# A change to a kernel

A Trainium2 kernel in raw Bass. Each change is traced through the code before it is run; then its result is given, and at the end why.

## The inputs

From the reference program:

~~~python
D_MODEL = 1024
BATCH = 1
SEQ = 1024
DEPTH = 1
DEC_BATCH = 8
DEC_SEQ = 1
PAST_LEN = 8192
PAGE_SIZE = 128
CONV_DIM = D_MODEL // 2
CONV_GROUPS = 8
CONV_WIDTH = 3
N_HEADS = 8
V_HEAD_DIM = (D_MODEL - CONV_DIM) // N_HEADS
QK_NOPE_DIM = 64
QK_ROPE_DIM = 32
Q_RANK = 384
KV_RANK = 256
MIX_DIM = CONV_DIM + N_HEADS * V_HEAD_DIM
IN_DIM = 3 * CONV_DIM + Q_RANK + KV_RANK + QK_ROPE_DIM
D_FF = -(-8 * D_MODEL // 768) * 256
ROPE_THETA = 10000.0
Q_BLOCK = 128
LN_EPS = 1e-5
RMS_EPS = 1e-6
ALPHA = (2 * DEPTH) ** 0.25
BETA = (8 * DEPTH) ** -0.25
SM_SCALE = (QK_NOPE_DIM + QK_ROPE_DIM) ** -0.5
NEG_INF = -1e30
kernel_name = 'hymba_conv_mla_deepnorm_adaln_step'
_drawn_inputs = setup_inputs
def setup_inputs(seed: int = 0) -> dict:
    key = jax.random.key(seed)
    ks = jax.random.split(key, 26)
    f32 = jnp.float32
    n_pages = PAST_LEN // PAGE_SIZE
    n_phys = (5 * DEC_BATCH * n_pages) // 4
    def nrm(k, shape, s):
        return jax.random.normal(k, shape, f32) * s
    page_table = jax.random.permutation(ks[5], n_phys)[:DEC_BATCH * n_pages].reshape(DEC_BATCH, n_pages).astype(jnp.int32)
    return {
        'x_prompt': nrm(ks[0], (BATCH, SEQ, D_MODEL), 1.0),
        'x_sample': nrm(ks[1], (DEC_BATCH, DEC_SEQ, D_MODEL), 1.0),
        'cache_latent': nrm(ks[2], (DEPTH, n_phys, PAGE_SIZE, KV_RANK), 1.0),
        'cache_k_rope': nrm(ks[3], (DEPTH, n_phys, PAGE_SIZE, QK_ROPE_DIM), 1.0),
        'state_conv': nrm(ks[4], (DEPTH, DEC_BATCH, CONV_WIDTH - 1, CONV_DIM), 1.0),
        'page_table': page_table,
        'c_prompt': nrm(ks[6], (BATCH, D_MODEL), 1.0),
        'c_sample': nrm(ks[7], (DEC_BATCH, D_MODEL), 1.0),
        'w_ada': nrm(ks[8], (DEPTH, D_MODEL, 6 * D_MODEL), 0.1 * D_MODEL ** -0.5),
        'b_ada': nrm(ks[9], (DEPTH, 6 * D_MODEL), 0.01),
        'w_in': nrm(ks[10], (DEPTH, D_MODEL, IN_DIM), D_MODEL ** -0.5),
        'conv_w': nrm(ks[11], (DEPTH, CONV_WIDTH, CONV_DIM), CONV_WIDTH ** -0.5),
        'g_q': 1.0 + nrm(ks[12], (DEPTH, Q_RANK), 0.02),
        'g_kv': 1.0 + nrm(ks[13], (DEPTH, KV_RANK), 0.02),
        'w_uq': nrm(ks[14], (DEPTH, Q_RANK, N_HEADS, QK_NOPE_DIM + QK_ROPE_DIM), Q_RANK ** -0.5),
        'w_uk': nrm(ks[15], (DEPTH, KV_RANK, N_HEADS, QK_NOPE_DIM), KV_RANK ** -0.5),
        'w_uv': nrm(ks[16], (DEPTH, KV_RANK, N_HEADS, V_HEAD_DIM), KV_RANK ** -0.5),
        'w_o': nrm(ks[17], (DEPTH, MIX_DIM, D_MODEL), BETA * MIX_DIM ** -0.5),
        'ln1_g': 1.0 + nrm(ks[18], (DEPTH, D_MODEL), 0.02),
        'ln1_b': nrm(ks[19], (DEPTH, D_MODEL), 0.01),
        'w_gate': nrm(ks[20], (DEPTH, D_MODEL, D_FF), D_MODEL ** -0.5),
        'w_up': nrm(ks[21], (DEPTH, D_MODEL, D_FF), D_MODEL ** -0.5),
        'w_down': nrm(ks[22], (DEPTH, D_FF, D_MODEL), BETA * D_FF ** -0.5),
        'ln2_g': 1.0 + nrm(ks[23], (DEPTH, D_MODEL), 0.02),
        'ln2_b': nrm(ks[24], (DEPTH, D_MODEL), 0.01),
    }
def setup_inputs(seed=0):
    import zlib
    import numpy as np
    out = dict(_drawn_inputs(seed))
    spreads = {}
    factors = {'cache_latent': 8.0,
     'cache_k_rope': 8.0,
     'g_q': 8.0,
     'g_kv': 2.703,
     'ln1_g': 2.79,
     'ln1_b': 5.432,
     'ln2_g': 2.904,
     'ln2_b': 5.696}
    for name, (base, spread) in spreads.items():
        noise = np.random.default_rng([zlib.crc32(name.encode()), seed]).standard_normal(out[name].shape)
        drawn = base * np.exp(spread * noise) if base else spread * noise
        out[name] = __import__('jax').numpy.asarray(drawn.astype(out[name].dtype))
    for name, factor in factors.items():
        out[name] = (out[name] * factor).astype(out[name].dtype)
    return out
~~~

## The kernel

This version passes the check below. Parts that the changes do not touch are left out, as marked.

~~~python
from contextlib import ExitStack
import concourse.bass as bass
from concourse import mybir
F32 = mybir.dt.float32
F32R = mybir.dt.float32r
I32 = mybir.dt.int32
U32 = mybir.dt.uint32
ALU = mybir.AluOpType
ACT = mybir.ActivationFunctionType
AX_X = mybir.AxisListType.X
P = 128
D = 1024
KD = D // P
SEQ = 1024
NS = 8
TT = SEQ + NS
CONV = 512
KC = CONV // P
H = 8
NOPE, ROPE, HD, VD = 64, 32, 96, 64
QR, KVR = 384, 256
# ... lines 22 to 24 left out
PAST = 8192
NPG = PAST // PAGE
NAT = QR + KVR + ROPE
# ... lines 28 to 33 left out
    def __init__(self, eng, sem, base=0):
        self.eng, self.sem, self.base, self.n = eng, sem, base, 0
# ... lines 36 to 46 left out
class Core:
    def __init__(self, nc, ctx):
        self.nc, self.ctx = nc, ctx
        self.stage_sems = []
        self.ps = ctx.enter_context(nc.psum_tensor("ps", [P, 8, 512], F32))
        self.ident = self.sb("ident", [P, P])
        self.modT = self.sb("modT", [P, 6 * KD, NS + 1])
        self.attn_sT = self.sb("attn_sT", [P, KC, NS])
    def sb(self, name, shape, dt=F32):
        return self.ctx.enter_context(self.nc.sbuf_tensor(name, shape, dt))
    def sem(self, name):
        self.stage_sems.append(self.nc.alloc_semaphore(name=name))
        return self.stage_sems[-1]
    def lasting_sem(self, name):
        return self.ctx.enter_context(self.nc.semaphore(name))
# ... lines 62 to 68 left out
TOK = 16
NGR = NS * PAST // (P * TOK)
GPS = NGR // NS
PARTS = 4
OW = KVR + 2
# ... lines 74 to 79 stand in the diff
    LOADS.append(("group", _g))
    if _g % 3 == 2 and FIRST + AHEAD + _g // 3 < FIRST + LATER:
        LOADS.append(("chunk", FIRST + AHEAD + _g // 3))
PLACE = {item: u for u, item in enumerate(LOADS)}
def phase_sample(core, io, S):
    nc = core.nc
    with ExitStack() as scope:
        def sb(name, shape, dt=F32):
            return scope.enter_context(nc.sbuf_tensor(name, shape, dt))
        sem = core.sem
        ps, ident, modT = core.ps, core.ident, core.modT
        ring = sb("ring", [P, RING, TOK * KVR])
        kraw = sb("kr_raw", [P, RING, TOK, ROPE])
        turned_rows = sb("rows_T", [P, 2 * TOK * (KVR + ROPE)])
        n0, n1, n2 = KD * NAT, KD * NAT + KQ * H * HD, KD * NAT + KQ * H * HD + KV * H * NOPE
        w_nat = turned_rows[:, 0:n0].rearrange("p (k n) -> p k n", n=NAT)
# ... lines 96 to 143 left out
        c_in, b_in, x_in, wn_in, wq_in, small_in = (sem(n) for n in (
# ... lines 145 to 147 left out
        lat_in = [sem(f"lat_in{j}") for j in range(RING)]
        kraw_in = [sem(f"kraw_in{j}") for j in range(RING)]
        row_out, ada_turned, padded, gather_set = sem("row_out"), sem("ada_turned"), sem("padded"), sem("gather_set")
        ada_sum, mod_out, ident_ok, idx_ok = sem("ada_sum"), sem("mod_out"), S["ident_ok"], sem("idx_ok")
        act1, pe1, dve1, out1 = sem("act1"), sem("pe1"), sem("dve1"), sem("out1")
        dve1_order, kn_read = sem("dve1_order"), sem("kn_read")
        turned, scored, s_out, summed, weighed, pT_clear = (sem(n) for n in (
            "rows_turned", "scored", "s_out", "s_summed", "weighed", "pT_clear"))
# ... lines 156 to 159 left out
        w_in_nat = io["w_in"][0].rearrange("(k p) n -> p k n", p=P)[:, :, 3 * CONV:]
# ... lines 161 to 168 left out
                                             "cqT", "latT", "q", "qT", "q_lat", "q_set"])}
        SLOTS = NGR + 6
# ... lines 171 to 177 stand in the diff
            return buffer("group", g).rearrange("p (i d) -> p i d", d=KVR)
        def wait_free(eng, kind, n):
            u = PLACE[kind, n]
            if u >= RING:
                used, m = LOADS[u - RING]
                eng.wait_ge(ada_sum if used == "chunk" else weighed, m + 1)
        def chunk_at(t):
            n = FIRST + AHEAD + (t - 5) // 3
# ... lines 186 to 191 stand in the diff
            return ps[:, PTURN if n == FIRST else MOD, 0:36]
        def mod_row(n):
            return 1 + n % 2 if n <= FIRST else MOD
        with nc.Block() as block:
            @block.sync
            def _(sp):
# ... lines 198 to 200 left out
                def store(s):
# ... lines 202 to 205 left out
                    stored_at = S["last_stored"] if s == NS - 1 else o_free[s % 2]
# ... lines 207 to 213 left out
                sp.dma_start(w_nat, w_in_nat).then_inc(wn_in, 16)
# ... lines 215 to 220 left out
                sp.dma_start(io["new_latent_sample"].rearrange("l b s r -> (l b s) r"), lat_s[:]).then_inc(out1, 16)
                sp.dma_start(io["new_k_rope_sample"].rearrange("l b s r -> (l b s) r"), kr_s[:]).then_inc(out1, 16)
                stored = 0
                for n in range(FIRST + AHEAD, FIRST + LATER):
                    while 3 * (n - FIRST - AHEAD) + 1 > GPS * stored + 9:
                        store(stored)
                        stored += 1
# ... lines 228 to 237 stand in the diff
                sp.wait_ge(o_free[1], 64 * (NS // 2))
            @block.gpsimd
            def _(pool):
                for g in range(PAGE // TOK):
                    pool.dma_start(S["pt"][g::PAGE // TOK, :].rearrange("q (s j) -> q s j", j=GPS),
                                   io["page_table"].rearrange("s (q j) -> q s j", j=GPS)).then_inc(S["pt_in"], 16)
                pool.iota(S["row"][:], [[0, 1]], base=0, channel_multiplier=1).then_inc(S["row_ok"], 1)
# ... lines 245 to 248 left out
                def join(s):
# ... lines 250 to 253 left out
                    for f in range(1, GPS):
                        part = o_all[:, s % 2, f]
                        pool.tensor_scalar(part, part, e4[:, s % 2, f:f + 1], None, ALU.mult).then_inc(merging, 1)
                        pool.wait_ge(merging, (2 * GPS - 2) * s + 2 * f)
                        last = pool.tensor_tensor(acc, acc, part, ALU.add)
# ... lines 259 to 263 left out
                for g in range(NGR):
                    wait_free(pool, "group", g)
                    if g >= RING:
                        pool.wait_ge(weighed, g - RING + 1)
                    ap = idx[:, g:g + 1].bitcast(U32)
                    pool.indirect_dma_start(buffer("group", g), None, lat_rows_d,
                                            bass.IndirectOffsetOnAxis(ap=ap, axis=0),
                                            bounds_check=n_rows - 1).then_inc(lat_in[g % RING], 16)
                    pool.indirect_dma_start(kraw[:, g % RING].rearrange("p i d -> p (i d)"), None, kr_rows_d,
                                            bass.IndirectOffsetOnAxis(ap=ap, axis=0),
                                            bounds_check=n_rows - 1).then_inc(kraw_in[g % RING], 16)
                    if g % GPS == 3 and g > 2 * GPS:
                        join(g // GPS - 2)
# ... lines 277 to 282 stand in the diff
                act.dma_start(cs[:], io["rope_sample"].partition_broadcast(NS)).then_inc(small_in, 16)
                act.wait_ge(c_in, 32)
                act.activation(csil, crow, ACT.Silu).then_inc(act1, 1)
                def row(n):
                    act.wait_ge(ada_sum, n + 1)
                    wait(act, ada_turned, n - 1)
                    act.activation(mod_part[:, n % 2], ps[:, mod_row(n), :], ACT.Copy).then_inc(row_out, 1)
# ... lines 290 to 292 left out
                act.activation(nat_part[:, 0:QR], ps[:, 3, 0:QR], ACT.Copy)
                act.activation(nat_part[:, QR:], ps[:, 4, 0:NAT - QR], ACT.Copy).then_inc(act1, 1)
# ... lines 295 to 301 left out
                for t in range(SLOTS):
                    g = t - 3
                    if 0 <= g < NGR:
                        act.wait_ge(weighed, g + 1)
                        act.activation(o_all[:, g // GPS % 2, g % GPS, 0:KVR], ps[:, PO, 0:KVR], ACT.Copy).then_inc(o_out, 1)
# ... lines 307 to 324 left out
                    for half in range(2):
                        g = t - 1
                        if 0 <= g < NGR:
                            act.wait_ge(scored, g + 1)
                            wait(act, summed, g)
                            act.activation(s_sb[:, 2 * half:2 * half + 2], ps[:, 2 * half:2 * half + 2, :], ACT.Copy).then_inc(s_out, 1)
                        g = t - 2
                        if half == 0 and 0 <= g < NGR:
                            act.wait_ge(p_turned, g + 1)
                            wait(act, weighed, g - 1)
                            if g == 0:
                                act.wait_ge(pT_clear, 1)
# ... lines 337 to 342 stand in the diff
                pe.wait_ge(act1, A["silu_c"])
                for k in range(KD):
# ... lines 345 to 347 left out
                pe.wait_ge(x_in, 16)
# ... lines 349 to 381 left out
                pe.wait_ge(wn_in, 16)
# ... lines 383 to 392 left out
                pe.matmul(ps[0:NS, 4, 0:NAT - QR], gather4[:, 0:NS], nat_part[:, QR:], start=True, stop=True).then_inc(pe1, 1)
# ... lines 394 to 471 left out
                def weigh(g):
# ... lines 473 to 478 left out
                    last.then_inc(weighed, 1)
# ... lines 480 to 495 left out
            def _(dve):
# ... lines 497 to 501 left out
                dve.wait_ge(S["pt_in"], 16 * (PAGE // TOK))
                dve.wait_ge(S["row_ok"], 1)
                order.mark(dve.tensor_scalar(S["row"][:], S["row"][:], PAGE // TOK - 1, None, ALU.bitwise_and))
                order.then(dve.tensor_scalar(S["idx"][:], S["pt"][:], PAGE // TOK, None, ALU.mult))
                dve.tensor_tensor(S["idx"][:], S["idx"][:], S["row"][:].to_broadcast([P, NGR]), ALU.add).then_inc(idx_ok, 1)
# ... lines 507 to 564 left out
                def turn_keys(g):
                    dve.wait_ge(kraw_in[g % RING], 16 * (g // RING + 1))
                    dve.transpose(krT[:, g % 2].rearrange("p i n -> p (i n)"),
                                  kraw[:, g % RING].rearrange("p i d -> p (i d)")).then_inc(turned, 1)
# ... lines 569 to 600 left out
                for t in range(SLOTS):
                    if 1 <= t < NGR:
                        dve.wait_ge(lat_in[t % RING], 16 * (t // RING + 1))
# ... lines 604 to 612 left out
                    if 1 <= t < NGR:
                        turn_rows(t, 2)
                    if 1 <= t < NGR:
# ... lines 616 to 629 left out
                        dve.wait_ge(mx_out, GPS * (s + 1))
                        dve.tensor_reduce(o_row[:, s % 2, KVR + 1:], m4[:, s % 2], AX_X, ALU.min).then_inc(top_out, 1)
# ... lines 632 to 637 stand in the diff
                dve.wait_ge(o_out, NGR)
                step.then(dve.tensor_scalar(final, parts[:, 0], e4[:, (NS - 1) % 2, 0:1], None, ALU.mult))
                for f in range(1, GPS):
                    last = dve.scalar_tensor_tensor(final, parts[:, f], e4[:, (NS - 1) % 2, f:f + 1], final, ALU.mult, ALU.add)
# ... lines 642 to 647 stand in the diff
        self.rows_in, self.top_out, self.e_out, self.normed, self.turned, self.oT_out, self.valued, self.done = (
            core.lasting_sem("join_" + n) for n in ("rows_in", "top", "e", "normed", "turned", "oT", "valued", "done"))
        self.order = core.lasting_sem("join_order")
# ... lines 651 to 705 left out
def phase_input(core, io, M):
    nc = core.nc
    ps, ident, modT, U, Mc = core.ps, core.ident, core.modT, M["U"], M["Mc"]
    sem = core.sem
    NT = SEQ // P
    HALF = KD // 2
    with ExitStack() as scope:
        def sb(name, shape, dt=F32):
            return scope.enter_context(nc.sbuf_tensor(name, shape, dt))
        def over(*tiles):
            with ExitStack() as inner:
                return [inner.enter_context(nc.sbuf_tensor(name, shape, dt)) for name, shape, dt in tiles]
        join = M["join"]
        (u32,) = over(("x_held", [P, 2 * D], F32), ("wn_held", [P, 2 * NAT], F32), ("u32", [P, 512], F32))[2:]
        (w_uv,) = over(("w_uv_s", [P, KV, H * VD], F32))
        whl_odd, raw = over(("wc_odd", [P, 2, KD, P], F32R), ("wc_raw", [P, 2, HALF, P], F32))
        ahead = M["ahead"]
        x_nat = ahead["x_nat"]
        hold_x = sb("input_x", [P, 2 * D + 2 * NAT + 512])
# ... lines 725 to 727 left out
        cn, gq, gkv, cs, sq = over(("cn", [P, 2, NAT], F32), ("gq", [P, QR], F32), ("gkv", [P, KVR], F32),
                                   ("cs", [P, NT, ROPE], F32), ("sq", [P, QR], F32))
        state, cw, x_s = over(("state", [2 * NS, CONV], F32), ("cw", [3, CONV], F32), ("x_s", [NS * KD, P], F32))
        hy, ci, o32 = sb("conv_hy", [P, TT]), sb("conv_in", [P, 2 + TT]), sb("conv_o", [P, 2, 384])
        whl_first = M["Mc_flat"][:, KD * NAT:KD * NAT + 2 * KD * P].rearrange("p (a k n) -> p a k n", a=2, k=KD)
        u_s = sb("u_s2", [P, KD, NS])
        stat = sb("stat", [P, 2, 6])
        kin = sb("kin", [P, ROPE])
# ... lines 736 to 744 stand in the diff
        turned, t_hi, t_lo, shifted, order_s, st_turned = (sem(n) for n in (
            "nb_turned", "nb_hi", "nb_lo", "nb_shifted", "nb_order", "nb_state"))
# ... lines 747 to 749 left out
        wc_hi, wc_lo, summed, read, gated, o_hi, o_lo, corder = (sem(n) for n in (
            "wc_hi", "wc_lo", "wc_summed", "wc_read", "wc_gated", "wc_ohi", "wc_olo", "wc_order"))
        w_nat, cqT, latT, krT = M["w_nat"], M["cqT"], M["latT"], M["krT"]
        stT, cwT, kept = M["stateT"], M["convT"], M["conv_kept"]
        M["first"] = first = FirstHeads(core, ahead)
        M["conv_read"], M["conv_done"] = (read, 2 * 3 * KC), (o_lo, 3 * KC)
        FIRST_AT = {2: 0, 3: 1, 4: 2, 5: 3, 7: 4}
        x_d = io["x_prompt"][0].rearrange("(t p) n -> t p n", p=P)
        w_d = io["w_in"][0].rearrange("(k p) n -> k p n", p=P)
        wc_d = io["w_in"][0].rearrange("(f k p) n -> f p k n", p=P, k=HALF)
        lat_d = io["new_latent_prompt"][0, 0].rearrange("(t p) r -> t p r", p=P)
        kr_d = io["new_k_rope_prompt"][0, 0].rearrange("(t p) r -> t p r", p=P)
        XB, TB = 6, 4
# ... lines 763 to 773 stand in the diff
            else:
                eng.wait_ge(x_in[t % 2], 16 * (t // 2))
# ... lines 776 to 783 left out
        with nc.Block() as block:
            @block.sync
            def _(sp):
                def load_x(t):
                    wait(sp, x_turned, 2 * (t - 1))
# ... lines 789 to 800 stand in the diff
                sp.dma_start(gq[:], io["g_q"][0].partition_broadcast(P)).then_inc(norm_in, 16)
                sp.dma_start(gkv[:], io["g_kv"][0].partition_broadcast(P)).then_inc(norm_in, 16)
# ... lines 803 to 807 left out
                for t in range(NT):
# ... lines 809 to 813 left out
                    if t == 5:
                        sp.wait_ge(x_turned, 2 * NT)
# ... lines 816 to 831 left out
            def _(pe):
                def turn_x(t):
                    wait_x(pe, t)
                    for h in range(2):
                        wait(pe, x_scaled, 2 * (t - 1) + h + 1)
# ... lines 837 to 839 left out
                        last.then_inc(x_turned, 1)
# ... lines 841 to 851 left out
                def project(t):
                    pe.wait_ge(u_lo, 2 * t + 2)
                    wait(pe, normed, t - 1)
# ... lines 855 to 862 stand in the diff
                                                 start=n == 0, stop=n == 3 * KD - 1)
                                n += 1
                    last.then_inc(projected, 1)
                def convolve(u):
# ... lines 867 to 875 left out
                    for k in range(KD):
                        for w, x in split_passes([whl(n)[:, hl, k] for hl in range(2)], [U[:, hl, k, t0:t0 + tn] for hl in range(2)]):
# ... lines 878 to 883 left out
                for c in range(KC):
# ... lines 885 to 894 left out
                pe.wait_ge(u_lo, 2 * NT)
# ... lines 896 to 906 left out
            def _(act):
# ... lines 908 to 916 stand in the diff
                    act.activation(latT[:, 0, :, token_cols(t)], ps[:, TB + 1, 0:KVR].rearrange("p (k n) -> p k n", n=P), ACT.Copy).then_inc(t_hi, 1)
                def split_hi(j):
# ... lines 919 to 921 left out
                        act.wait_ge(join.done, 2)
# ... lines 923 to 932 stand in the diff
                    b = 2 * (t % 2)
# ... lines 934 to 951 left out
                for n in range(NC):
# ... lines 953 to 960 left out
                    if n % 3 == 0:
                        for c, (t0, tn) in enumerate(CH):
# ... lines 963 to 965 left out
                            act.activation(hy[:, t0:t0 + tn], ps[:, u % 6, 0:tn], ACT.Copy).then_inc(read, 1)
                    if n % 3 == 2:
                        for c, (t0, tn) in enumerate(CH):
                            v = 3 * (n // 3) + c
                            act.wait_ge(gated, v + 1)
                            act.activation(Mc[:, 0, n // 3, t0:t0 + tn], o32[:, v % 2, 0:tn], ACT.Copy).then_inc(o_hi, 1)
            @block.gpsimd
            def _(pool):
                for n in range(2 * NT):
                    t, h = n // 2, n % 2
                    at = U[:, :, 4 * h:4 * h + 4, token_cols(t)]
                    pool.wait_ge(u_hi, n + 1)
                    pool.tensor_tensor(at[:, 1], u32[:].rearrange("p (k n) -> p k n", n=P), at[:, 0].bitcast(F32), ALU.subtract).then_inc(u_lo, 1)
# ... lines 979 to 981 left out
            def _(dve):
                order = Order(dve, order_s)
                usorder = Order(dve, us_order)
                def modulate(t, h):
# ... lines 986 to 989 left out
                    dve.wait_ge(x_turned, n + 1)
                    wait(dve, u_lo, n)
# ... lines 992 to 1000 stand in the diff
                    order.mark(dve.tensor_copy(krT[ROPE * 2:ROPE * 3, 0, tok], ps[0:ROPE, TB + 1, 256:384]))
                    order.mark(dve.tensor_tensor(cqT[:, 1, :, tok], ps[:, TB, 0:QR].rearrange("p (k n) -> p k n", n=P),
                                                 cqT[:, 0, :, tok].bitcast(F32), ALU.subtract))
                    order.then(dve.tensor_tensor(latT[:, 1, :, tok], ps[:, TB + 1, 0:KVR].rearrange("p (k n) -> p k n", n=P),
                                                 latT[:, 0, :, tok].bitcast(F32), ALU.subtract))
                    dve.tensor_tensor(krT[ROPE * 2:ROPE * 3, 1, tok], ps[0:ROPE, TB + 1, 256:384],
                                      krT[ROPE * 2:ROPE * 3, 0, tok].bitcast(F32), ALU.subtract).then_inc(t_lo, 1)
                def split_lo(j):
                    n, f = halves[j]
                    dve.wait_ge(wc_hi, j + 1)
# ... lines 1011 to 1020 stand in the diff
                order.mark(dve.tensor_copy(stT[:].rearrange("p c s j -> p (c s j)"), ps[:, TB, 0:64]))
# ... lines 1022 to 1027 left out
                usorder.mark(dve.tensor_tensor(U[:, 1, :, SEQ:], u_s[:], U[:, 0, :, SEQ:].bitcast(F32), ALU.subtract))
# ... lines 1029 to 1070 left out
                for n in range(NC):
# ... lines 1072 to 1091 left out
                    if n % 3 == 2:
                        for c, (t0, tn) in enumerate(CH):
# ... lines 1094 to 1100 left out
                            dve.tensor_tensor(Mc[:, 1, k, t0:t0 + tn], o32[:, v % 2, 0:tn],
                                              Mc[:, 0, k, t0:t0 + tn].bitcast(F32), ALU.subtract).then_inc(o_lo, 1)
                dve.wait_ge(o_lo, 3 * KC)
class FirstHeads:
# ... lines 1105 to 1128 left out
    def split_hi(self, act, j):
        if j < 3:
            act.wait_ge(self.qk_in, 16 * 7)
            act.activation(self.parts[j][0][:, 0], self.parts[j][1], ACT.Copy).then_inc(self.hi, 1)
        else:
            act.wait_ge(self.v_in[j - 3], 16)
            act.activation(self.uv[:, 0, j - 3], self.v_raw[:], ACT.Copy).then_inc(self.hi, 1)
    def split_lo(self, dve, j):
        dve.wait_ge(self.hi, j + 1)
        if j < 3:
            w, raw = self.parts[j]
            dve.tensor_tensor(w[:, 1], raw, w[:, 0].bitcast(F32), ALU.subtract).then_inc(self.lo, 1)
        else:
            dve.tensor_tensor(self.uv[:, 1, j - 3], self.v_raw[:], self.uv[:, 0, j - 3].bitcast(F32), ALU.subtract).then_inc(self.lo, 1)
# ... lines 1143 to 1148 left out
def phase_prompt_attention(core, io, M):
    nc = core.nc
    ps, ident = core.ps, core.ident
    sem = core.sem
    cqT, latT, krT, Ma = M["cqT"], M["latT"], M["krT"], M["Ma"]
    NT = SEQ // P
    input_sems = core.taken_sems()
    with ExitStack() as scope:
        def sb(name, shape, dt=F32):
            return scope.enter_context(nc.sbuf_tensor(name, shape, dt))
# ... lines 1159 to 1174 left out
        M["attention_done"] = (a_lo_last := sem("pa_a_lo"), NU // 4)
# ... lines 1176 to 1190 left out
        turned, pt_act, pt_dve, weighed = (sem("pa_" + n) for n in ("turned", "pt_act", "pt_dve", "weighed"))
# ... lines 1192 to 1234 left out
        with nc.Block() as block:
# ... lines 1236 to 1256 left out
            def _(pool):
                def rotary(item):
                    kind, g, c, bank = item
# ... lines 1260 to 1263 left out
                    pool.tensor_tensor(at[:, 1], r1[NOPE:HD], at[:, 0].bitcast(F32), ALU.subtract).then_inc(r_lo, 1)
                def out_lo(k):
# ... lines 1266 to 1269 left out
                    pool.tensor_tensor(at[:, 1], o32[:], at[:, 0].bitcast(F32), ALU.subtract).then_inc(a_lo, 1)
# ... lines 1271 to 1290 left out
            def _(act):
                def split_q(j):
# ... lines 1293 to 1295 left out
                    act.activation(uq2[:, j % 2, 0], uq_raw, ACT.Copy).then_inc(uq_hi, 1)
                def split_k(i):
# ... lines 1298 to 1300 left out
                    act.activation(uk2[:, 0], uk, ACT.Copy).then_inc(uk_hi, 1)
                def item_hi(item):
                    kind, i, c, bank = item
# ... lines 1304 to 1312 left out
                    if kind == "v":
                        act.activation(V[:, c, :], ps[:, bank, :], ACT.Copy).then_inc(v_out, 1)
                def rotary_hi(item):
                    kind, g, c, bank = item
                    act.wait_ge(r_sum, count(item))
                    act.activation(QT[NOPE:HD, g % 2, 0, c * 512:(c + 1) * 512], r1[NOPE:HD], ACT.Copy).then_inc(r_hi, 1)
# ... lines 1319 to 1325 left out
                def copy_turned(u):
                    for b in OF_UNIT[u]:
                        k0, n = BATCHES[b][1:]
                        if BY_ACT[b]:
                            act.wait_ge(turned, b + 1)
                            wait(act, weighed, u // 2 - 1)
# ... lines 1332 to 1377 left out
            def _(pe):
# ... lines 1379 to 1387 left out
                def project(item):
                    kind, i, c, bank = item
# ... lines 1390 to 1484 left out
            def _(dve):
# ... lines 1486 to 1492 left out
                def item_first(item):
                    kind, i, c, bank = item
# ... lines 1495 to 1503 left out
                def item_second(item):
                    kind, i, c, bank = item
# ... lines 1506 to 1511 left out
                def key_low(item, hh):
                    kind, i, c, bank = item
# ... lines 1514 to 1573 left out
        self.core, self.banks, self.x_rows = core, banks, x_rows
# ... lines 1575 to 1584 left out
        self.gb_in, self.x_in, self.turned = s("gb_in"), [s(f"x_in{j}") for j in range(nb)], s("turned")
# ... lines 1586 to 1682 left out
        self.w_in = [core.lasting_sem("head_in0"), core.lasting_sem("head_in1")]
# ... lines 1684 to 1709 left out
def phase_output_ffn(core, io, M):
    nc = core.nc
    ps, ident, modT = core.ps, core.ident, core.modT
    sem = core.sem
    X, Xh, head = M["X"], M["Xh"], M["head"]
# ... lines 1715 to 1717 left out
    with ExitStack() as outer:
        def f32(scope, name, shape, dt=F32):
            return scope.enter_context(nc.sbuf_tensor(name, shape, dt))
# ... lines 1721 to 1749 left out
        back, u_order, u_32, u_hi, u_lo = (sem("u2_" + n) for n in ("back", "order", "32", "hi", "lo"))
# ... lines 1751 to 1782 left out
        with nc.Block() as block:
# ... lines 1784 to 1850 left out
            def _(pe):
# ... lines 1852 to 1938 left out
                for p, (s, c) in enumerate(START):
                    if p == 0:
                        pe.wait_ge(gu_lo, 2)
                        pe.wait_ge(u_lo, 6)
                    elif p == 1:
                        pe.wait_ge(u_lo, 12)
# ... lines 1945 to 1948 left out
                    if p == 4:
                        pe.wait_ge(u_lo, 18)
# ... lines 1951 to 1990 left out
            def _(act):
                def split_hi(m):
                    act.wait_ge(w_in_s[m % 2], 16 * ((m - HEAD) // 2 + 1))
                    act.activation(wo[:, m, 0], wo_raw[:, m % 2], ACT.Copy).then_inc(w_hi, 1)
                def event(what, t):
# ... lines 1996 to 1998 left out
                    elif t < 8:
                        act.wait_ge(summed, 8 * (t // 3 + 1))
                        for h in range(2):
                            act.wait_ge(u_32, 2 * t + h + 1)
                            act.activation(Xh[h][:, 0, :, t * P:(t + 1) * P], four(t, h), ACT.Copy).then_inc(u_hi, 1)
                def split_gu(s, passes):
                    act.wait_ge(gu_in[s], 32 * passes)
                    for j in range(2):
                        act.activation(w[:, s, j, 0], raw[:, s, j], ACT.Copy).then_inc(gu_hi, 1)
                def split_d(s):
                    act.activation(wd[:, s, 0], raw_d[:, s], ACT.Copy).then_inc(d_hi, 1)
                def hidden(at, b, s, c, before, reused=None):
# ... lines 2011 to 2018 left out
                    act.activation(hid[:, s, 0, t0:t0 + tn], h32[:, b, 0:tn], ACT.Copy).then_inc(h_hi, 1)
# ... lines 2020 to 2107 left out
            def _(dve):
                order, order_u = Order(dve, us_order), Order(dve, u_order)
                def event(what, t):
# ... lines 2111 to 2113 left out
                    elif t < 8:
# ... lines 2115 to 2118 left out
                        for h in range(2):
                            dve.wait_ge(u_hi, 2 * t + h + 1)
                            dve.tensor_tensor(Xh[h][:, 1, :, t * P:(t + 1) * P], four(t, h),
                                              Xh[h][:, 0, :, t * P:(t + 1) * P].bitcast(F32), ALU.subtract).then_inc(u_lo, 1)
                    else:
                        for h in range(2):
                            dve.wait_ge(back, 2 * t + h + 1)
                            part = us[:, 4 * h:4 * h + 4]
# ... lines 2127 to 2130 left out
                            dve.tensor_tensor(Xh[h][:, 1, :, SEQ:], part, Xh[h][:, 0, :, SEQ:].bitcast(F32),
                                              ALU.subtract).then_inc(u_lo, 1)
                def split_lo(s, n):
                    for j in range(2):
                        dve.wait_ge(gu_hi, n * 2 + j + 1)
                        dve.tensor_tensor(w[:, s, j, 1], raw[:, s, j], w[:, s, j, 0].bitcast(F32), ALU.subtract).then_inc(gu_lo, 1)
                def split_d(s, n):
                    dve.wait_ge(d_hi, n + 1)
                    dve.tensor_tensor(wd[:, s, 1], raw_d[:, s], wd[:, s, 0].bitcast(F32), ALU.subtract).then_inc(d_lo, 1)
                def hidden(at, b, s, c, before):
# ... lines 2141 to 2147 left out
                    dve.tensor_tensor(hid[:, s, 1, t0:t0 + tn], h32[:, b, 0:tn],
                                      hid[:, s, 0, t0:t0 + tn].bitcast(F32), ALU.subtract).then_inc(h_lo, 1)
# ... lines 2150 to 2167 left out
                for m in range(HEAD, KD):
                    dve.wait_ge(w_hi, m - HEAD + 1)
                    dve.tensor_tensor(wo[:, m, 1], wo_raw[:, m % 2], wo[:, m, 0].bitcast(F32), ALU.subtract).then_inc(w_lo, 1)
# ... lines 2171 to 2196 left out
                dve.wait_ge(u_lo, 18)
# ... lines 2198 to 2236 left out
def build(nc, io):
    with ExitStack() as ctx:
        core = Core(nc, ctx)
# ... lines 2240 to 2246 stand in the diff
                below.enter_context(nc.sbuf_tensor(name + "_below", [P, cols], F32))
            ahead["x_nat"] = below.enter_context(nc.sbuf_tensor("x_nat", [P, 2, D], F32))
            ahead["wn_raw"] = below.enter_context(nc.sbuf_tensor("wn_raw", [P, 2, NAT], F32))
        decode_scope = ExitStack()
        with decode_scope:
            def sb(name, shape, dt=F32):
                return decode_scope.enter_context(nc.sbuf_tensor(name, shape, dt))
            S = dict(new_token, ahead=ahead, kr_s=sb("kr_s", [NS, ROPE]),
                     q32=sb("q_lat32", [P, NS, 8, 32]), zk=sb("q_rope32", [P, NS, 32]),
                     pt=sb("pt", [P, NGR], I32), row=sb("row", [P, 1], I32), idx=sb("idx", [P, NGR], I32),
                     pt_in=core.lasting_sem("pt_in"), row_ok=core.lasting_sem("row_ok"), ident_ok=core.lasting_sem("ident_ok"))
            phase_sample(core, io, S)
            core.end_stage()
        prompt(core, io, new_token, ahead)
def prompt(core, io, new_token, ahead):
# ... lines 2262 to 2280 stand in the diff
    with ExitStack() as scope:
        def sb(name, shape, dt=F32):
            return scope.enter_context(nc.sbuf_tensor(name, shape, dt))
        M["head"] = OutputHead(core)
        M["cqT"], M["latT"] = sb("cqT_hl", [P, 2, KQ, SEQ], F32R), sb("latT_hl", [P, 2, KV, SEQ], F32R)
        with ExitStack() as inner:
            M["U"] = inner.enter_context(nc.sbuf_tensor("U", [P, 2, KD, TT], F32R))
            M["stateT"] = inner.enter_context(nc.sbuf_tensor("stateT", [P, KC, NS, 2], F32))
            M["convT"] = inner.enter_context(nc.sbuf_tensor("convT", [P, KC, 3], F32))
            with ExitStack() as join_scope:
                M["join"] = DecodeJoin(core, join_scope, new_token)
                phase_input(core, io, M)
        phase_prompt_attention(core, io, M)
    phase_output_ffn(core, io, M)
# ... lines 2295 to 2299 left out
_INS = ['x_prompt', 'x_sample', 'cache_latent', 'cache_k_rope', 'state_conv', 'page_table', 'c_prompt', 'c_sample',
        'w_ada', 'b_ada', 'w_in', 'conv_w', 'g_q', 'g_kv', 'w_uq', 'w_uk', 'w_uv', 'w_o', 'ln1_g', 'ln1_b',
        'w_gate', 'w_up', 'w_down', 'ln2_g', 'ln2_b']
_OUTS = [('y_prompt', (1, SEQ, D)), ('y_sample', (NS, 1, D)), ('new_latent_prompt', (1, 1, SEQ, KVR)),
         ('new_k_rope_prompt', (1, 1, SEQ, ROPE)), ('new_conv_prompt', (1, 1, 2, CONV)),
# ... lines 2305 to 2316 left out
    arrays, io = {}, {}
    for name, a in given.items():
        arrays[f"in_{name}"] = a
        io[name] = nc.dram_tensor(f"in_{name}", a.shape, mybir.dt.from_np(a.dtype), kind="ExternalInput").ap()
    for name, shape in _OUTS:
        io[name] = nc.dram_tensor(f"out_{name}", shape, F32, kind="ExternalOutput").ap()
# ... lines 2323 to 2325 left out
~~~

## The check

Each version is built for the chip and then run in the instruction-level simulator with its race detector on. The run must end, and the outputs must be finite and agree with the reference within bounds. A version can fail by a data race, a semaphore race, a deadlock, NaN or inf, wrong values, a read of memory that it has not written, or a refusal by the build. The simulator fills memory that was never written with NaN and refuses most reads of bytes that still belong to an earlier tile. The race detector takes semaphore waits and drains, with what follows from them, as order. Queue order serves between TensorE's matmuls and transposes, except in the row-tile case below; on another engine it does not order a compute instruction's write after an earlier compute instruction's read, whatever the distance. It also counts as data races, when nothing orders them, two engines on one PSUM bank and 32-partition quadrant, reads included; two matmuls from different row tiles of one tiling mode into one bank and quadrant; and two Pool instructions in which different Q7 cores both read or both write the same 16 partitions, the cores being counted from each operand's start partition. A wait on an engine's compute instruction covers its earlier compute instructions. Most reads of SBUF or PSUM bytes last written under another tensor's name are refused, padding included.

## Change 1, to the kernel above

~~~diff
--- before.py
+++ after.py
@@ -74,6 +74,7 @@
 RING = 6
 FIRST, LATER = 4, 8
 AHEAD = 1
+LAST_SLOTS = 4
 CHUNK_SEMS = 8
 LOADS = [("chunk", n) for n in range(FIRST + AHEAD)]
 for _g in range(NGR):
@@ -171,7 +172,7 @@
         def row_of(s):
             return o_row[:, s % 2]
         def buffer(kind, n):
-            return ring[:, PLACE[kind, n] % RING]
+            return ring[:, (PLACE[kind, n] + LAST_SLOTS) % RING]
         def chunk(n):
             return buffer("chunk", n).rearrange("p (k c) -> p k c", c=512)
         def rows_of(g):
@@ -186,6 +187,11 @@
             return n if t >= 5 and t % 3 == 2 and n < FIRST + LATER else None
         def wait_chunk(eng, n):
             eng.wait_ge(ada_in[n % CHUNK_SEMS], 16 * (n // CHUNK_SEMS + 1))
+        ahead = S["ahead"]
+        def ahead_raw(k):
+            if k < 2:
+                return ahead["wn_raw"][:, k]
+            return ahead["wn_in_Mc"][:, k - 2] if k < 6 else ahead["wn_in_Ma"][:, k - 6]
         def sums_of(n):
             if n < FIRST:
                 return ps[:, 0, 0:36]
@@ -228,10 +234,12 @@
                     load_chunk(n)
                 for s in range(stored, NS - 1):
                     store(s)
-                ahead = S["ahead"]
                 for t in range(2):
                     sp.dma_start(ahead["x_nat"][:, t], io["x_prompt"][0, t * P:(t + 1) * P, :]).then_inc(ahead["x_in"][t], 16)
                     sp.dma_start(ahead["wn_raw"][:, t], io["w_in"][0, t * P:(t + 1) * P, 3 * CONV:]).then_inc(ahead["wn_in"][t], 16)
+                for k in range(2, KD):
+                    sp.wait_ge(weighed, NGR - 4 if k < 6 else NGR - 2)
+                    sp.dma_start(ahead_raw(k), io["w_in"][0, k * P:(k + 1) * P, 3 * CONV:]).then_inc(ahead["wn_in"][2 if k < 6 else 3], 16)
                 store(NS - 1)
                 sp.wait_ge(out1, 32)
                 sp.wait_ge(o_free[0], 64 * (NS // 2 + 1))
@@ -277,6 +285,9 @@
                 join(NS - 2)
             @block.scalar
             def _(act):
+                def ahead_hi(k):
+                    act.wait_ge(ahead["wn_in"][k if k < 2 else 2 if k < 6 else 3], 16 if k < 2 else 64 if k < 6 else 32)
+                    act.activation(ahead["w_nat"][0][:, k], ahead_raw(k), ACT.Copy).then_inc(ahead["wn_hi"], 1)
                 act.dma_start(xs[:], io["x_sample"].rearrange("b s d -> (b s) d")).then_inc(x_in, 16)
                 act.dma_start(g_q[:], io["g_q"][0].partition_broadcast(NS)).then_inc(small_in, 16)
                 act.dma_start(g_kv[:], io["g_kv"][0].partition_broadcast(NS)).then_inc(small_in, 16)
@@ -337,6 +348,13 @@
                             act.activation(pT[:, g % 2, :, :, 0:H],
                                            ps[:, PTURN, :].rearrange("p (i c h) -> p i c h", i=4, c=4)[:, :, :, 0:H],
                                            ACT.Copy).then_inc(pT_out, 1)
+                    if t == NGR + 1:
+                        act.wait_ge(out1, 32)
+                        act.wait_ge(weighed, NGR - 3)
+                        for k in range(KD // 2):
+                            ahead_hi(k)
+                for k in range(KD // 2, KD):
+                    ahead_hi(k)
             @block.tensor
             def _(pe):
                 pe.wait_ge(ident_ok, 2)
@@ -632,6 +650,12 @@
                 dve.wait_ge(mod_out, FIRST + LATER)
                 order.mark(dve.tensor_scalar(modT[:, 2 * KD:3 * KD], modT[:, 2 * KD:3 * KD], 1.0, None, ALU.add))
                 order.then(dve.tensor_scalar(modT[:, 4 * KD:], modT[:, 4 * KD:], 1.0, None, ALU.add))
+                def ahead_lo(k):
+                    dve.wait_ge(ahead["wn_hi"], k + 1)
+                    dve.tensor_tensor(ahead["w_nat"][1][:, k], ahead_raw(k), ahead["w_nat"][0][:, k].bitcast(F32), ALU.subtract)\
+                       .then_inc(ahead["wn_lo"], 1)
+                for k in range(KD // 2):
+                    ahead_lo(k)
                 final, parts = row_of(NS - 1)[:, 0:KVR + 1], o_all[:, (NS - 1) % 2]
                 step = Order(dve, last_order)
                 dve.wait_ge(e_out, NS)
@@ -642,6 +666,9 @@
                     if f < GPS - 1:
                         step.then(last)
                 last.then_inc(merged_last, 1)
+                for k in range(KD // 2, KD):
+                    ahead_lo(k)
+                dve.wait_ge(ahead["wn_lo"], KD)
 class DecodeJoin:
     def __init__(self, core, scope, S):
         self.core, self.lat_s, self.s_new, self.last_stored = core, S["lat_s"], S["s_new"], S["last_stored"]
@@ -736,9 +763,7 @@
         t1 = sb("rt1", [P, 2, 16])
         t2 = sb("rt2", [P, 2, 16])
         x_in, small_in, norm_in = [sem("pi_x_in0"), sem("pi_x_in1")], sem("pi_small_in"), sem("pi_norm_in")
-        wn_in = ahead["wn_in"] + [sem(f"pi_wn_in{k}") for k in range(2, KD)]
-        x_turned, x_scaled, x_32, u_hi, u_lo, wn_hi, wn_lo = (sem("pi_" + n) for n in (
-            "x_turned", "x_scaled", "x_32", "u_hi", "u_lo", "wn_hi", "wn_lo"))
+        x_turned, x_scaled, x_32, u_hi, u_lo = (sem("pi_" + n) for n in ("x_turned", "x_scaled", "x_32", "u_hi", "u_lo"))
         us_turned, us_order = sem("pi_us_turned"), sem("pi_us_order")
         projected, sq1, squared, mean, root, normed = (sem(n) for n in (
             "nb_projected", "nb_sq1", "nb_squared", "nb_mean", "nb_root", "nb_normed"))
@@ -763,11 +788,6 @@
         NC = 3 * KC
         cols = [(n // 3) * P + CONV * (0, 2, 1)[n % 3] for n in range(NC)]
         halves = [(n, f) for n in range(NC) for f in range(2)]
-        def wn_raw(k):
-            if k < 2:
-                return ahead["wn_raw"][:, k]
-            part, at = (M["wn_in_Mc"], k - 2) if k < 6 else (M["wn_in_Ma"], k - 6)
-            return part[:, at]
         def wait_x(eng, t):
             if t < 2:
                 eng.wait_ge(ahead["x_in"][t], 16)
@@ -789,12 +809,8 @@
                     sp.dma_start(x_nat[:, t % 2], x_d[t]).then_inc(x_in[t % 2], 16)
                 def load_conv(j):
                     n, f = halves[j]
-                    if j == 0:
-                        sp.wait_ge(wn_lo, KD)
                     wait(sp, wc_lo, j - 1)
                     sp.dma_start(raw[:, f], wc_d[f][:, :, cols[n]:cols[n] + P]).then_inc(wc_in[f], 16)
-                for k in range(2, KD):
-                    sp.dma_start(wn_raw(k), w_d[k][:, 3 * CONV:]).then_inc(wn_in[k], 16)
                 sp.dma_start(x_s[:], io["x_sample"].rearrange("b s (k d) -> (b s k) d", d=P)).then_inc(small_in, 16)
                 sp.dma_start(state[:], io["state_conv"].rearrange("l s j n -> (l s j) n")).then_inc(small_in, 16)
                 sp.dma_start(cw[:], io["conv_w"][0]).then_inc(small_in, 16)
@@ -855,8 +871,6 @@
                     for b, at in ((0, slice(0, QR)), (1, slice(QR, NAT))):
                         n = 0
                         for k in range(KD):
-                            if t == 0 and b == 0:
-                                pe.wait_ge(wn_lo, k + 1)
                             left = [U[:, hl, k, t * P:(t + 1) * P] for hl in range(2)]
                             for x, w in split_passes(left, [w_nat[hl][:, k, at] for hl in range(2)]):
                                 last = pe.matmul(ps[:, 2 * (t % 2) + b, 0:at.stop - at.start], x, w,
@@ -908,9 +922,6 @@
                 def high_x(t, h):
                     act.wait_ge(x_32, 2 * t + h + 1)
                     act.activation(U[:, 0, 4 * h:4 * h + 4, token_cols(t)], u32[:].rearrange("p (k n) -> p k n", n=P), ACT.Copy).then_inc(u_hi, 1)
-                def high_w(k):
-                    act.wait_ge(wn_in[k], 16)
-                    act.activation(w_nat[0][:, k], wn_raw(k), ACT.Copy).then_inc(wn_hi, 1)
                 def hi(t):
                     act.wait_ge(turned, t + 1)
                     act.activation(cqT[:, 0, :, token_cols(t)], ps[:, TB, 0:QR].rearrange("p (k n) -> p k n", n=P), ACT.Copy)
@@ -923,10 +934,7 @@
                     wait(act, summed, 3 * (n - 1))
                     act.activation(whl(n)[:, 0, f * HALF:(f + 1) * HALF], raw[:, f], ACT.Copy).then_inc(wc_hi, 1)
                 high_x(0, 0)
-                high_w(0)
                 high_x(0, 1)
-                for k in range(1, KD):
-                    high_w(k)
                 high_x(1, 0)
                 high_x(1, 1)
                 for t in range(NT):
@@ -992,9 +1000,6 @@
                     dve.tensor_tensor(at, x, scale, ALU.mult).then_inc(x_scaled, 1)
                     dve.wait_ge(x_scaled, n + 1)
                     dve.tensor_tensor(at, at, shift, ALU.add).then_inc(x_32, 1)
-                def low_w(k):
-                    dve.wait_ge(wn_hi, k + 1)
-                    dve.tensor_tensor(w_nat[1][:, k], wn_raw(k), w_nat[0][:, k].bitcast(F32), ALU.subtract).then_inc(wn_lo, 1)
                 def lo(t):
                     dve.wait_ge(t_hi, t + 1)
                     tok = token_cols(t)
@@ -1011,10 +1016,7 @@
                     at = whl(n)[:, :, f * HALF:(f + 1) * HALF]
                     dve.tensor_tensor(at[:, 1], raw[:, f], at[:, 0].bitcast(F32), ALU.subtract).then_inc(wc_lo, 1)
                 modulate(0, 0)
-                low_w(0)
                 modulate(0, 1)
-                for k in range(1, KD):
-                    low_w(k)
                 modulate(1, 0)
                 modulate(1, 1)
                 dve.wait_ge(st_turned, 1)
@@ -2240,7 +2242,14 @@
         io["o_scratch"] = nc.dram_tensor("o_scratch", [NS, PARTS, H, OW], F32, kind="Internal").ap()
         new_token = dict(lat_s=core.sb("lat_s", [NS, KVR]), s_new=core.sb("s_new", [NS, H]),
                          last_stored=core.lasting_sem("last_stored"))
-        ahead = dict(x_in=[core.lasting_sem(f"ahead_x{t}") for t in range(2)], wn_in=[core.lasting_sem(f"ahead_w{t}") for t in range(2)])
+        ahead = dict(x_in=[core.lasting_sem(f"ahead_x{t}") for t in range(2)], wn_in=[core.lasting_sem(f"ahead_w{t}") for t in range(4)],
+                     wn_hi=core.lasting_sem("ahead_wn_hi"), wn_lo=core.lasting_sem("ahead_wn_lo"))
+        with ExitStack() as behind:
+            wide = behind.enter_context(nc.sbuf_tensor("w_nat_hi", [P, KD, NAT], F32R))
+            ahead["wn_in_Mc"] = behind.enter_context(nc.sbuf_tensor("wn_in_Mc", [P, 4, NAT], F32))
+            behind.enter_context(nc.sbuf_tensor("Mc_last", [P, 2 * KC * TT - (KD + 4) * NAT], F32))
+            ahead["w_nat"] = [wide, behind.enter_context(nc.sbuf_tensor("w_nat_lo", [P, KD, NAT], F32R))]
+            ahead["wn_in_Ma"] = behind.enter_context(nc.sbuf_tensor("wn_in_Ma", [P, 2, NAT], F32))
         with ExitStack() as below:
             for name, cols in (("mix", 2 * 2 * KC * TT), ("kept", KC * (2 + NS)), ("cq_lat", 2 * (KQ + KV) * SEQ),
                                ("u", 2 * KD * TT), ("state_conv_T", KC * NS * 2 + KC * 3)):
@@ -2262,19 +2271,17 @@
     nc = core.nc
     io["x1_scratch"] = nc.dram_tensor("x1_scratch", [TT, D], F32, kind="Internal").ap()
     with ExitStack() as behind:
-        behind.enter_context(nc.sbuf_tensor("Mc_first", [P, KD * NAT], F32))
-        wn_in_Mc = behind.enter_context(nc.sbuf_tensor("wn_in_Mc", [P, 4, NAT], F32))
-        behind.enter_context(nc.sbuf_tensor("Mc_last", [P, 2 * KC * TT - (KD + 4) * NAT], F32))
+        behind.enter_context(nc.sbuf_tensor("Mc_all", [P, 2 * KC * TT], F32))
         ahead["qkv_w"] = behind.enter_context(nc.sbuf_tensor("qkv_w", [P, 4 * D], F32R))
         ahead["qk_raw"] = behind.enter_context(nc.sbuf_tensor("qk_raw", [P, D], F32))
         ahead["mask"] = behind.enter_context(nc.sbuf_tensor("mask", [P, P], F32))
         behind.enter_context(nc.sbuf_tensor("Ma_middle", [P, KD * NAT - 5 * D - P], F32))
-        wn_in_Ma = behind.enter_context(nc.sbuf_tensor("wn_in_Ma", [P, 2, NAT], F32))
+        behind.enter_context(nc.sbuf_tensor("krT_first", [P, 2 * NAT], F32))
         behind.enter_context(nc.sbuf_tensor("krT_end", [P, 2 * SEQ - 2 * NAT], F32))
         ahead["v_raw"] = behind.enter_context(nc.sbuf_tensor("v_raw", [P, H * VD], F32))
     Mc, Ma = core.sb("mix_conv", [P, 2, KC, TT], F32R), core.sb("mix_attn", [P, 2, KC, TT], F32R)
     c_flat, a_flat = (m[:].rearrange("p a k t -> p (a k t)") for m in (Mc, Ma))
-    M = dict(ahead=ahead, wn_in_Mc=wn_in_Mc, wn_in_Ma=wn_in_Ma, Mc=Mc, Ma=Ma, Xh=(Mc, Ma), X=lambda hl, k: (Mc, Ma)[k // KC][:, hl, k % KC, :],
+    M = dict(ahead=ahead, Mc=Mc, Ma=Ma, Xh=(Mc, Ma), X=lambda hl, k: (Mc, Ma)[k // KC][:, hl, k % KC, :],
              Mc_flat=c_flat, w_nat=[f[:, 0:KD * NAT].rearrange("p (k n) -> p k n", n=NAT) for f in (c_flat, a_flat)],
              krT=a_flat[:, KD * NAT:KD * NAT + 2 * SEQ].rearrange("p (a t) -> p a t", a=2),
              conv_kept=core.sb("conv_kept", [P, KC, 2 + NS]))
~~~

### Trace

1. The hunks in order.
- `LAST_SLOTS = 4` is added, and `buffer` rotates the ring slot by 4.
- `ahead_raw(k)` chooses `wn_raw`, `wn_in_Mc` or `wn_in_Ma`.
- SP loads k = 2..7 inside the sample phase, on `wn_in[2]` and `wn_in[3]`.
- ACT gains `ahead_hi`, writing `ahead["w_nat"][0]`. Four calls come at t = NGR+1 and four after the loop.
- DVE gains `ahead_lo`, writing `ahead["w_nat"][1]`, four before and four after the last merge, plus a wait on `wn_lo`.
- `phase_input` loses `wn_raw`, its loads, `high_w`, `low_w`, and the PE and SP waits on `wn_lo`.
- `build` gets a scope `behind` with `w_nat_hi`, `wn_in_Mc`, `Mc_last`, `w_nat_lo`, `wn_in_Ma`.
- `prompt` replaces its fillers by `Mc_all` and `krT_first`. `M` loses the two raw parts and keeps its `w_nat` line.

2. Sizes. NAT = 672 and KD*NAT = 5376 words. TT = 1032, so 2*KC*TT = 8256. From the common base, in words: `w_nat_hi` 0..5376, `wn_in_Mc` 5376..8064, `Mc_last` 192 words to 8256, `w_nat_lo` 8256..13632, `wn_in_Ma` 13632..14976. In `prompt`, `Mc_all` is 8256 words, then `qkv_w` 4096, `qk_raw` 1024, `mask` 128 and `Ma_middle` 128, ending at 13632. `krT_first` takes 1344. So the later tensors keep their places, and `mix_conv` starts at 0 and `mix_attn` at 8256. The new names cover exactly the bytes of the two flat views. Space does not grow.

3. What lies under them in the sample phase? The scope is closed before `decode_scope` opens, so addresses are reused. NGR = 32. `kr_s` 32, `q32` 2048, `zk` 256, `pt` 32, `row` 8 with padding and `idx` 32 words total 2408. The ring follows with 4096 words per slot: slot 0 is 2408..6504, slot 1 to 10600, slot 2 to 14696, slot 3 to 18792.

4. Which groups last use these slots? Five chunks lead `LOADS`, and chunks 5..11 follow g = 2, 5, ..., 20. For g >= 21 the place is 12+g, and the slot is (16+g)%6. g = 26 gives 0, 27 gives 1, 28 gives 2, 29 gives 3, 30 gives 4, 31 gives 5. First trip: chunk 0 is in slot 4. `wait_free` compares places RING apart, and the constant shift keeps those pairs.

5. SP loads. k = 2..5 write 5376..8064, in slots 0 and 1, whose last groups are 26 and 27. `weighed` >= 28 means group 27 has been weighed, so both slots are free. k = 6, 7 write 13632..14976, in slots 2 and 3, whose last groups are 28 and 29. `weighed` >= 30 covers both. The rotation and constants agree.

6. ACT writes. `ahead_hi(0..3)` writes 0..2688, over `kr_s`, `q32`, `zk`, `pt`, `row`, `idx` and the start of slot 0. The `kr_s` store is covered by `act.wait_ge(out1, 32)`. At t = 32 ACT took `act.wait_ge(scored, 32)`, and at t = 33, half 0, `p_turned` >= 32, so score matmuls on the queries should be finished and the gathers that read `idx` have landed. The full use of `q32` and `zk` is in left-out lines. `ahead_hi(4..7)` ends at 5376, in slot 0. Those writes are covered.

7. DVE writes. `ahead_lo(0)` writes from 8256; the four early ones end at 10944, in slots 1 and 2, last groups 27 and 28. ACT's `act.wait_ge(weighed, NGR - 3)` is 29, and DVE takes `wn_hi` >= k+1 afterwards. That covers group 28. The late four end at 13632, still in slot 2. Both operands are SBUF at the same start partition, and an fp32 minus a bitcast hi is the form used elsewhere.

8. Are the shared DMA semaphores sound? `wn_in[2]` has four loads and is awaited only at 64; `wn_in[3]` has two and is awaited at 32. The DMA page of the Trainium skill warns against partial counts with several DMAs in flight. Here only the full total is used.

9. Deadlock? ACT at t = 33 needs SP to load k = 2, 3, and SP first stores samples up to s = 6, then needs `weighed` 28. PE's last weigh needs `pT_out` for g = 31, issued just before the ACT block. k = 6, 7 come after ACT's loop and need only `weighed` 30. Whether store(6) needs an ACT result later than t = 33 sits in lines 202 to 205 and 307 to 324, left out. Nothing printed closes a cycle. DVE's early `ahead_lo` waits only for the ACT block, which does not need DVE's final merge.

10. Removed waits. PE's `wn_lo` wait and the SP wait before conv loads go away with the work. DVE's `dve.wait_ge(ahead["wn_lo"], KD)` ends the sample block, so every split has landed before `phase_input`. Order is kept.

11. Who writes the bytes that `project` reads, and under which name? PE reads `w_nat[hl][:, k, at]`. In `phase_input`, `w_nat` comes from `w_nat, cqT, latT, krT = M["w_nat"], ...`. In `prompt`, `M` still has `w_nat=[f[:, 0:KD * NAT].rearrange(...) for f in (c_flat, a_flat)]`, views of `mix_conv` and `mix_attn`. Before, `high_w` and `low_w` wrote through those same views. Both are deleted. The writers now are `ahead_hi` and `ahead_lo`, into tensors `w_nat_hi` and `w_nat_lo`. The addresses match (step 2), but the last write carries another tensor's name.

12. Could something rebind it? All code from the `M` construction to the scope is printed in the hunk, and `M["w_nat"]` is not replaced by `ahead["w_nat"]`; what follows sets `head`, `cqT`, `latT`, `U`, `stateT`, `convT`, `join`. `phase_input` never names `ahead["w_nat"]` in printed lines. By contrast, `x_nat = ahead["x_nat"]` reads its early load through the handle that wrote it. For t = 0, b = 0, k = 0 the first matmul reads `mix_conv` words 0..384, last written as `w_nat_hi`. The check refuses this.

13. Weighing. Slot rotation, weighed counts and semaphore totals all close; a hidden store dependency in step 9 is only possible. The read in step 11 occurs on every schedule, at the first projection matmul. The values would have been right by address, but the name rule refuses them. The forecast is a refused read of another tile's bytes.

Verdict before the run: it reads memory that it has not written, or goes out of bounds (chance of passing: 8 in 100).

### Result

The version read memory that it had not written, or went out of bounds.

~~~text
RuntimeError: Attempt to read data for sbuf tensor mix_conv (id: 74) accessed memory that's potentially conflicting with
  - w_nat_hi (line 2248, 
~~~

## Trying a fix

Step 11 already found this fault: the refused tensor, `mix_conv` (id 74), is its `M["w_nat"][0]` view, and `w_nat_hi`, line 2248, is its writer. The message is cut there. The repair must give `project` the writers' handles; the `mix_attn` view over `w_nat_lo` needs the same.

~~~diff
--- before.py
+++ after.py
@@ -2283,5 +2283,5 @@
     c_flat, a_flat = (m[:].rearrange("p a k t -> p (a k t)") for m in (Mc, Ma))
     M = dict(ahead=ahead, Mc=Mc, Ma=Ma, Xh=(Mc, Ma), X=lambda hl, k: (Mc, Ma)[k // KC][:, hl, k % KC, :],
-             Mc_flat=c_flat, w_nat=[f[:, 0:KD * NAT].rearrange("p (k n) -> p k n", n=NAT) for f in (c_flat, a_flat)],
+             Mc_flat=c_flat, w_nat=ahead["w_nat"],
              krT=a_flat[:, KD * NAT:KD * NAT + 2 * SEQ].rearrange("p (a t) -> p a t", a=2),
              conv_kept=core.sb("conv_kept", [P, KC, 2 + NS]))
~~~

Both halves are then read through `w_nat_hi` and `w_nat_lo`, with the same `[P, KD, NAT]` shape, F32R type and addresses, so no count or space total moves. `x_nat` is already read through such an early handle. The remaining risks are a left-out user of the old views, and a race or semaphore fault in the early splits that the refusal hid. The printed waits cover the splits, so a pass is much more likely. Chance of passing: 87 in 100.

The patched version passed the check.

The pass confirms that no other fault stopped this version under the checker. The patched version was not run on a chip. The patch only quiets the check: `w_nat_hi` and `w_nat_lo` lie at the addresses of the old views, so the same bytes are read in the same order. It gives up nothing of the change. The forecast's "The printed waits cover the splits" goes too far: for `q32` and `zk` it rests on left-out lines.

## Why change 1 failed

The rule that decides comes from the check's text: most reads of bytes last written under another tensor's name are refused, and the read by `project`'s matmul is one of them. Before the change, `high_w` and `low_w` wrote through the same `M["w_nat"]` views that `project` reads.

With matching addresses and the DVE wait on `wn_lo` ending the sample phase's work, a chip would read the intended weights. Only the checker objects (chip not run).

The trace in hindsight. The forecast was right. Step 11 decided it, by comparing the handle written with the handle read, and step 12 found no rebinding.

Two side statements are inexact, and neither bears on the forecast. Step 2 says that the new names cover exactly the bytes of the two flat views. The first three fill `mix_conv` exactly, but the other two end at word 14976, while `mix_attn` runs from 8256 to 16512. `w_nat_hi` and `w_nat_lo` match the two `[:, 0:KD * NAT]` slices exactly. Step 9 says that ACT at t = 33 needs the loads of k = 2, 3. `ahead_hi(2)` waits for 64 on `wn_in[2]`, so it needs all of k = 2..5, which still ask only for `weighed` 28.

Step 3's 8 words for `row` assume the padding. Step 6 on `q32` and `zk`, and step 9 on the stores and on `weigh`'s wait for `pT_out`, rested on left-out lines. The patched version keeps the rotation, thresholds, early loads and moved splits, and it passed, which settles those doubts under the checker. No second fault showed.

To carry over. When a change moves the writes of a buffer to a new tensor laid over the same addresses, follow every remaining reader back to its handle. For most reads, equal addresses and sound ordering do not satisfy this check if the reader still uses the old tensor's view.
